# A change to a kernel

A Trainium2 kernel in raw Bass. Each change is traced through the code before it is run; then its result is given, and at the end why.

## The inputs

From the reference program:

~~~python
D_MODEL = 2048
BATCH = 1
SEQ = 256
DEPTH = 2
N_A_LAYERS = DEPTH // 2
N_B_LAYERS = DEPTH - N_A_LAYERS
RMS_EPS = 1e-6
L2_EPS = 1e-6
NEG_INF = -1e30
FORCE_SCORE = 1e4
GDN_QK_HEADS = 16
GDN_V_HEADS = 32
GDN_HEAD_DIM = 128
GDN_QK_DIM = GDN_QK_HEADS * GDN_HEAD_DIM
GDN_V_DIM = GDN_V_HEADS * GDN_HEAD_DIM
GDN_CONV_DIM = 2 * GDN_QK_DIM + GDN_V_DIM
GDN_CONV = 4
GDN_CHUNK = 64
GDN_IN_DIM = GDN_CONV_DIM + GDN_V_DIM + 2 * GDN_V_HEADS
NSA_HEADS = 16
NSA_KV_GROUPS = 4
NSA_HEADS_PER_GROUP = NSA_HEADS // NSA_KV_GROUPS
NSA_HEAD_DIM = 128
NSA_Q_DIM = NSA_HEADS * NSA_HEAD_DIM
NSA_IN_DIM = NSA_Q_DIM + 3 * NSA_HEADS
NSA_KV_DIM = 6 * NSA_KV_GROUPS * NSA_HEAD_DIM
CMP_BLOCK = 32
CMP_STRIDE = 16
CMP_HIDDEN = 256
SEL_BLOCK = 64
SEL_COUNT = 16
WINDOW = 512
Q_BLOCK = 128
SEL_RATIO = SEL_BLOCK // CMP_STRIDE
SEL_OVERLAP_W = (1.0, 2.0, 2.0, 2.0, 1.0)
FFN_HIDDEN = -(-8 * D_MODEL // (3 * 256)) * 256
kernel_name = "yoco_gdn_nsa_hybrid"
~~~

The reference program's inputs, by name, type and shape:

~~~text
x: float32 [1, 256, 2048]
mixer_norm_g: float32 [2, 2048]
ffn_norm_g: float32 [2, 2048]
ffn_w_gate_up: float32 [2, 2048, 11264]
ffn_w_down: float32 [2, 5632, 2048]
gdn_w_in: float32 [1, 2048, 12352]
gdn_conv_w: float32 [1, 4, 8192]
gdn_a_log: float32 [1, 32]
gdn_dt_bias: float32 [1, 32]
gdn_out_norm_g: float32 [1, 128]
gdn_w_out: float32 [1, 4096, 2048]
kv_norm_g: float32 [2048]
kv_w: float32 [2048, 3072]
cmp_pos: float32 [32, 128]
cmp_w1_k: float32 [4096, 256]
cmp_w2_k: float32 [256, 128]
cmp_w1_v: float32 [4096, 256]
cmp_w2_v: float32 [256, 128]
nsa_w_in: float32 [1, 2048, 2096]
nsa_w_out: float32 [1, 2048, 2048]
final_norm_g: float32 [2048]
~~~

## The kernel

This version passes the check below. Parts that the changes do not touch are left out, as marked.

~~~python
import concourse.bass as bass
from concourse import mybir
from contextlib import ExitStack
P = 128
SEQ, DM = 256, 2048
NT = SEQ // P
KT = DM // P
COLS = 512
CHK = 4
CHUNK = CHK * COLS
PIECE = CHUNK // 2
WS = 4
HEADS = 32
GROUPS = 8
# ... lines 15 to 23 left out
C_GDN = 16 * GROUPS
# ... lines 25 to 37 left out
MORE = 8 * (FBLK - 1)
RING = 6
O_FFN0 = 2 * B_FFN0
O_KV, O_CMP, O_ATT, O_FFN1 = [2 * b + MORE for b in (B_KV, B_CMP, B_ATT, B_FFN1)]
O_END = 2 * CHUNKS + 2 * MORE
def surplus(o):
    return MORE * ((o >= O_KV - 8) + (o >= O_END - 8))
K_ID, K_TRI, K_ONE = [P * i for i in range(3)]
K_EPS = 3 * P
K_NH = K_EPS + 1
K_EARLY = 3 * P + 16
K_CAP, K_STRT, K_M1, K_M1T, K_LV = [K_EARLY + P * i for i in range(5)]
K_I32 = K_LV + QUADS * 32
K_C1 = K_I32 + 32
K_D1 = K_C1 + 32
K_D0 = K_D1 + P
K_CD = K_D1 + 2 * P
K_CV = K_CD + NT * CB
K_SL = K_CV + NT * CB
K_END = K_SL + 16
A_CONV, A_GAIN = 0, GROUPS * 32
A_ALOG = A_GAIN + 5 * KT
A_DT = A_ALOG + HEADS
A_ONG = A_DT + HEADS
A_POS = A_ONG + 1
A_END = A_POS + CMPB
GW = 36
AW = 28
# ... lines 66 to 77 stand in the diff
            {16 + n + n // 2 * 2: ("z", n) for n in range(8)} | {18 + n + n // 2 * 2: ("out", n) for n in range(8)}
    slots, part, n = {}, None, 0
    for word in GDN_PIECES[it].split():
        if word.isdigit():
            slots[int(word)], n = (part, n), n + 1
        else:
            part, n = word.rstrip("0123456789"), int(word.lstrip("abcdefghijklmnopqrstuvwxyz") or 0)
    return slots
def gdn_accs():
# ... lines 87 to 93 stand in the diff
                turn = 1 - turn
            accs[it, part, n] = turn
    return accs
ACCS = gdn_accs()
def gdn_acc(it, part, n):
    return ACCS.get((it, part, n), 0) if isinstance(it, int) and it in GDN_PIECES else GDN_ACC.get(part, 0)
GDN_PAIR = {"gates1": 0, "gates1b": 0, "gates2": 0, "qk_t": 1, "ss": 1, "k_t": 0, "kkqk": 1, "v_t": 1, "v_t2": 1,
            "nw": 1, "ru": 0, "v0": 1, "s": 0, "ks": 1, "v1": 0, "o": 0, "o_t": 1}
for _lv in range(LEVELS):
    GDN_PAIR |= {f"y{_lv}": 0, f"t{_lv}": 1}
def gdn_table(which, text):
    return sorted([(int(hs), name, GDN_PAIR.get(name), which) for hs, *names in (line.split() for line in
                  text.strip().split("\n")) for name in names], key=lambda e: e[0])
SOLVE_STEPS = gdn_table(SOLVE, """
    0 y0
    1 t0
    2 u0 conv_v0a
    3 y1 conv_v0b
    4 t1
    5 u1 conv_v1a y2 strict conv_v1b
    7 silu_v t2 u2
    10 y3
    11 t3 u3
    13 y4
    14 t4
    15 u4 v_t2 y5
    16 t5 u5 nw
    18 ru
    19 v0
    20 s
    21 ks
    22 v1 fill
    23 o
    26 osum
# ... lines 128 to 149 stand in the diff
    7 dif
    9 qk_t conv_qk0a
    11 conv_qk0b conv_qk1a
    12 conv_qk1b
    16 silu_qk
    17 squares
    18 ss
    19 decay
    22 qkn
    23 v_t beta
    24 qk1
    25 kkqk
    28 k_t
    29 nr init masks""")
FIRST_STEPS = gdn_table(ONCE, """
    8 gates1
    10 gates1b
    13 gates2""") + gdn_table(PREP, """
    8 qk_t conv_qk0a conv_qk0b
    9 conv_qk1a
    11 conv_qk1b
    12 silu_qk
    14 squares
    17 ss fill factors qkn
    20 v_t dif k_t
    21 beta kkqk decay
    22 qk1 nr init
    23 masks""")
SOLVE_1 = gdn_table(SOLVE, """
    0 y0
    1 t0
    2 u0 conv_v0a
    3 y1 conv_v0b
    4 t1
    5 u1 conv_v1a y2 strict conv_v1b
    7 silu_v t2 u2
    10 y3
    11 t3 u3
# ... lines 188 to 192 left out
    19 v0
    21 s
    23 ks v1
    24 o fill osum
    27 oscale
    31 o_t""")
PREP_1 = gdn_table(PREP, """
    1 factors
    9 dif qk_t conv_qk0a
    11 conv_qk0b conv_qk1a
    13 conv_qk1b
    16 silu_qk
    17 squares decay
    18 ss
    21 qkn
    22 beta
    23 v_t
    25 qk1
    26 kkqk k_t
    28 nr init
    29 masks""")
SOLVE_7 = gdn_table(SOLVE, """
    0 y0
    1 t0
    2 u0 conv_v0a
    3 y1 conv_v0b
    4 t1
    5 u1 conv_v1a y2 strict conv_v1b
    7 silu_v t2 u2
    10 y3
    11 t3 u3
    13 y4
    14 t4
# ... lines 226 to 236 stand in the diff
    9 dif qk_t conv_qk0a
    11 conv_qk0b conv_qk1a
    15 conv_qk1b
    16 silu_qk squares
    18 decay ss
    21 qkn
    22 beta
    24 v_t qk1
    25 kkqk
    26 k_t nr init
    28 masks""")
# ... lines 248 to 254 stand in the diff
    return [(name, p, which) for h, name, p, which in table if h == hs]
def att_run(part, g, lo=0, hi=8):
    return [(part, g, n) for n in range(lo, hi)]
ATT_ORDER = [piece for part, g in (("q", 0), ("q", 1), ("q", 2), ("out", 0), ("q", 3), ("out", 1), ("out", 2), ("out", 3))
             for piece in att_run(part, g)]
ATT_COUNTS = (8, 12, 12, 12, 10, 10)
ATT_PIECES = [ATT_ORDER[sum(ATT_COUNTS[:it]):sum(ATT_COUNTS[:it + 1])] for it in range(len(ATT_COUNTS))]
ATT_BASE = [sum(len(p) for p in ATT_PIECES[:it]) for it in range(len(ATT_PIECES))]
ATT_PAIR = {"gates": 0, "gates_f": 0, "sc1a": 0, "sc0a": 1, "sc1b": 0, "sc0b": 1, "pt1a": 0, "pt0a": 1, "pva": 0,
            "ptc": 1, "pvc": 1, "pt1b": 0, "pt0b": 1, "pvb": 0, "o_t": 0, "q_t": 1}
def att_table(text):
    return [(int(at), name, ATT_PAIR.get(name)) for at, *names in (line.split() for line in text.strip().split("\n"))
            for name in names]
ATT_ONCE = att_table("""
    7 gates
    8 q_t gates_f""")
ATT_CHAIN_1 = att_table("""
    0 sc1a mx1a sc0a sc1b mx0a scc
    3 scs sc0b
    4 mx1b mx0b pt0a pt1a
    6 ptc
    7 pva
    8 pt1b pt0b
    9 pvc pvb
    12 o_t
    14 q_t""")
ATT_CHAIN_2 = att_table("""
# ... lines 282 to 311 left out
    15 q_t""")
ATT_CHAINS = {0: ATT_ONCE, 1: ATT_CHAIN_1, 2: ATT_CHAIN_2, 3: ATT_CHAIN_3, 4: ATT_CHAIN_4, KVG + 1: []}
def att_steps(it, at):
    return [(name, p, it if name == "q_t" or it == 0 else it - 1) for s, name, p in ATT_CHAINS[it]
            if s == at and not (name == "q_t" and it == KVG)]
class Phase:
    def __init__(self, start, lists, lo=0, hi=0, body=()):
        self.start, self.lo, self.hi = dict(start), lo, hi
        self.per = {k: sum(q == k for q, _ in body) for k in start}
        self.base, self.index = {}, {}
        n = dict(start)
        its = sorted([i for i in lists if i < lo]) + (["body"] if hi > lo else []) + sorted(i for i in lists if i >= hi)
        for i in its:
            self.base[i] = dict(n)
            seen = {k: 0 for k in n}
            self.index[i] = {}
            for pair, name in (body if i == "body" else lists[i]):
                self.index[i][name] = (pair, seen[pair])
                seen[pair] += 1
            times = hi - lo if i == "body" else 1
            n = {k: n[k] + times * seen[k] for k in n}
        self.end = n
    def before(self, name, it):
        key = it if isinstance(it, int) and it in self.base else "body"
        pair, at = self.index[key][name]
        value = self.base[key][pair] + at
        return value if key != "body" else (it - self.lo) * self.per[pair] + value
    def after(self, name, it):
# ... lines 340 to 346 stand in the diff
            uses.append((f"a{gdn_acc(it, part, n)}", f"{part}{n // 2}"))
        if part in ("qk", "v", "z") and n == 7:
            uses.append((f"a{gdn_acc(it, part, n)}", part))
        uses += [(f"x{p}", m) for m, p, _ in gdn_steps(key, hs) if p is not None]
    return uses
def ffn_uses(up, down):
    uses = [("a0", "gate"), ("a1", "up")] if up else []
    uses = [("a0", "m16"), ("a1", "m57")] if up and down else uses
    uses += [(f"a{k % 2}", f"down{k}") for k in range(4)] if down else []
    return uses + ([("x0", "hid_t")] if up else [])
def att_uses(it):
    uses, pieces = [], ATT_PIECES[it]
    for at in range(16):
        if at < len(pieces):
            part, g, n = pieces[at]
            if part == "q" and n == 7:
                uses.append((f"a{g % 2}", f"q{g}"))
            if part == "out" and n % 2:
                uses.append((f"a{n // 2 % 2}", f"out{g}{n // 2}"))
        uses += [(f"x{p}", f"{name}{g}") for name, p, g in att_steps(it, at) if p is not None]
    return uses
NORM_USES = [(f"x{r % 2}", f"norm{r}") for r in range(4)]
KV_TURNED = (0, 1, 2, 4)
KV_ORDER = ["k k k k", "k k k k", "k k c k c k c", "k c k k c k", "k c k c c k k", "k k k k"]
def kv_chunks():
    out, cmp_ = [], 0
    for s, kinds in enumerate(KV_ORDER):
        k = 0
        for kind in kinds.split():
            out.append(("kv", s, k) if kind == "k" else ("cmp", cmp_ // 4, cmp_ % 4))
            k, cmp_ = k + (kind == "k"), cmp_ + (kind == "c")
    return out
KV_CHUNKS = kv_chunks()
KV_AT = {chunk: i for i, chunk in enumerate(KV_CHUNKS)}
HID_AT, W2_AT = ("kv", 4, 3), ("kv", 5, 1)
BLOCKS0_HI, BLOCKS1_HI, HC_OUT = ("kv", 1, 2), ("kv", 3, 0), (("kv", 3, 1), ("kv", 4, 2))
BLOCKS_AT = ((("kv", 1, 1), ("kv", 1, 2), ("kv", 1, 3)), (("kv", 2, 2), ("kv", 2, 3), ("kv", 3, 0)))
# ... lines 384 to 390 stand in the diff
NORM2 = Phase(FFN0.end, {0: NORM_USES})
KV = Phase(NORM2.end, {0: KV_USES})
NORM3 = Phase(KV.end, {0: NORM_USES})
ATTN = Phase(NORM3.end, {it: att_uses(it) for it in range(KVG + 2)})
NORM4 = Phase(ATTN.end, {0: NORM_USES})
FFN1 = Phase(NORM4.end, {0: ffn_uses(True, False), 1: ffn_uses(True, True), FBLK - 1: ffn_uses(True, True),
                         FBLK: ffn_uses(False, True)}, 2, FBLK - 1, ffn_uses(True, True))
class Chain:
    def __init__(self, eng, semaphore):
        self.eng, self.sem, self.n, self.seen = eng, semaphore, 0, 0
    def link(self, instruction):
        instruction.then_inc(self.sem, 1)
        self.n, self.seen = self.n + 1, self.seen + 1
        self.eng.wait_ge(self.sem, self.n)
    def loop(self, lo, hi, per, body):
        base = self.n
        with self.eng.Fori(lo, hi) as it:
            self.n, self.seen = (it - lo) * per + base, 0
            body(it)
            assert self.seen == per, (self.seen, per)
        self.n = base + (hi - lo) * per
def build(nc, stream, consts, params, tails, w2, gfin, x, xt, out):
    f32, f32r = mybir.dt.float32, mybir.dt.float32r
    ALU, ACT, AX = mybir.AluOpType, mybir.ActivationFunctionType, mybir.AxisListType
    MUL, ADD, SUB = ALU.mult, ALU.add, ALU.subtract
    ds = bass.ds
    D_SC = float(P) ** -0.5
    ONE = dict(start=True, stop=True)
    ctx = ExitStack()
    rows_dram = nc.dram_tensor("gdn_rows", (GROUPS, 1024), f32, kind="Internal").ap()
# ... lines 421 to 426 left out
    with ctx:
# ... lines 428 to 430 left out
        A_HI, A_LO, B_HI, B_LO = (sb(n, [P, CHK * SEQ], f32r) for n in ("A_HI", "A_LO", "B_HI", "B_LO"))
# ... lines 432 to 437 left out
        GA, GP, CW, SM = sb("GA", [P, GROUPS * GW]), sb("GP", [P, GW]), sb("CW", [P, 32]), sb("SM", [P, 24])
# ... lines 439 to 485 left out
        BLOCKS = [((TR, UR), (NR, YQ)), ((A_HI, A_LO), (B_HI, B_LO))]
# ... lines 487 to 495 left out
        gfs = w(2 * 1024, DM)
        fin_junk, fin_parts = w(4 * 1024, NT * DM), SM[:, 8:16]
        (in_head, in_const, in_masks, sm_zero, x_first, tail_in, w2_in, fin_in, pad_zero, hi_ready, lo_ready, w_used, x_hi, sumsq, rstd, tail_hi, tail_lo,
         gate_abs, gate_exp, gate_ea, gate_ln, gate_g, gate_cum, gate_fac, rows_out, rows_in, conv_done, silu_done, sq_done, rb_done,
         qkn_done, qk1_done, cw_ready, gp_ready, dif_done, exp_done, n_ready, n_hi, n_strict, tu_fill, tu_ready, nc_done, nm_done, u_turned, u_ready, osq_done, osum_done,
         ors_done, o_scaled, act_hi, xp_done, xp_hi, xp_lo, mx_done, p_exp, sc_max, sc_exp, pc_ready,
         att_done, fin_mean, y_dve, y_act, out_done, dve_chain, pool_chain,
         t_done, m1_out, mix, silu_f, hid_done, z_step, z_hi, z_lo, act_lo, cmp_out, t0_done, h_t0) = (sem(n) for n in (
             "in_head in_const in_masks sm_zero x_first tail_in w2_in fin_in pad_zero hi_ready lo_ready w_used x_hi sumsq rstd tail_hi tail_lo "
             "gate_abs gate_exp gate_ea gate_ln gate_g gate_cum gate_fac rows_out rows_in conv_done silu_done sq_done rb_done "
             "qkn_done qk1_done cw_ready gp_ready dif_done exp_done n_ready n_hi n_strict tu_fill tu_ready nc_done nm_done u_turned u_ready osq_done osum_done "
             "ors_done o_scaled act_hi xp_done xp_hi xp_lo mx_done p_exp sc_max sc_exp pc_ready "
             "att_done fin_mean y_dve y_act out_done dve_chain pool_chain "
             "t_done m1_out mix silu_f hid_done z_step z_hi z_lo act_lo cmp_out t0_done h_t0").split())
        x_in = [sem(f"x_in{i}") for i in range(NT)]
        xt_in = [sem(f"xt_in{i}") for i in range(4)]
        raw_full = [sem(f"raw_full{i}") for i in range(RING)]
        acc_out = [sem(f"acc_out{i}") for i in range(2)]
        side_full = [sem(f"side_full{i}") for i in range(2)]
        c_out = [sem(f"c_out{i}") for i in range(NT)]
        side_out = [sem(f"side_out{i}") for i in range(2)]
        def wait_past(eng, semaphore, n):
            if not (isinstance(n, int) and n == 0):
                eng.wait_ge(semaphore, n)
        def gdn_c(it):
            counts = {n: len(gdn_slots(n)) for n in range(GROUPS + 2)}
            return sum(counts[n] for n in range(it)) if isinstance(it, int) else it * 32 + (counts[0] + counts[1] - 64)
        def gdn_pieces(it):
# ... lines 524 to 530 stand in the diff
            return {0: ob, FBLK: ob + 32 * FBLK - 40}[it] if isinstance(it, int) and it in (0, FBLK) else it * 32 + (ob - 16)
        def ffn_raw(base, it):
            return it * 24 + (2 * base - 8)
        def raw_at(base, it, wrap, kind, piece):
            if kind == "d" and wrap:
                tile, sem_, n = raw_piece(piece), raw_full[piece % RAWS], 4 * (FBLK - 1) + piece // RAWS + 1
                return tile, sem_, 16 * n + ffn_loads(base)
            s = piece % RING
            tile = RAW[:, s, :] if s < RAWS else raw_more[s - RAWS]
            n = it * 64 + (64 * (wrap - 1) + 16 * (piece // RING + 1))
            return tile, raw_full[s], n + (ffn_loads(base) if s < RAWS else 64 * (FBLK - 1) * (base == B_FFN1))
        def ffn_loads(base):
            return (2 * base + 16) * (16 // RAWS) - (32 * (FBLK - 1) if base == B_FFN1 else 0)
        def kv_done(*chunk):
            return O_KV + 2 * KV_AT[chunk] + 2
        def ffn_ahead(it, e):
            if e < 32:
                return FFN_OPS[e], 0
            last = isinstance(it, int) and it == FBLK - 1
            return (("d", e - 32, e - 32) if last else FFN_OPS[e - 32]), 1
        def att_act(g):
            return (TR, UR) if g % 2 else (A_HI, A_LO)
        def att_last(g):
            return O_ATT + 1 + [p for it in ATT_PIECES for p in it].index(("out", g, 7))
        def raw_piece(h):
            return RAW[:, h % RAWS, :]
        def products(pe, c, h, acc, hi, lo, first, last, base=0):
            pe.wait_ge(lo_ready, c + (h + 1))
# ... lines 559 to 583 left out
        def tail_tensor(pe, nth, n):
            wait_past(pe, side_out[0], n)
            pe.wait_ge(tail_lo, nth + 1)
            for kt in range(KT):
                both = (A_HI, A_LO)[kt // 8][:, kt % 8 * P:(kt % 8 + 1) * P]
# ... lines 589 to 621 left out
        def gdn_step_tensor(pe, name, p, g, it):
            if p is None:
                return
            wait_past(pe, side_out[p], GDN.before(name, it))
            dst = SIDE[p]
            kind, lv = name[0], int(name[1:]) if name[1:].isdigit() else None
            if name == "gates1":
                pe.wait_ge(in_const, 16)
                tail_tensor(pe, 0, GDN.before(name, it))
            elif name == "gates1b":
                tail_fold(pe, GDN.before(name, it), E)
# ... lines 633 to 642 left out
            elif name == "qk_t":
                pe.wait_ge(acc_out[gdn_acc(it, "qk", 7)], GDN.after("qk", it))
                turn(by_block(tokraw), p)
            elif name == "v_t":
                pe.wait_ge(acc_out[gdn_acc(it, "v", 7)], GDN.after("v", it))
# ... lines 648 to 698 left out
            elif name == "v0":
                gdn_done(pe, "ru", it)
                unit_products(p, UF, vb, 4)
            elif name == "s":
                gdn_done(pe, "v0", it)
# ... lines 704 to 706 left out
            elif name == "ks":
# ... lines 708 to 715 left out
            elif name == "v1":
                gdn_done(pe, "ks", it)
                unit_products(p, UF, vb[:, 512:1024], 4, 512)
            elif name == "o":
                gdn_done(pe, "v1", it)
# ... lines 721 to 726 left out
        def gdn_tensor(pe, it):
            c, pieces = gdn_c(it), gdn_pieces(it)
            first, last = (isinstance(it, int) and it == n for n in (0, GROUPS + 1))
            for hs in range(32):
                part, n, h = pieces.get(hs, (None, 0, 0))
                acc, k = gdn_acc(it, part, n), n // 2
                if part in ("out", "old"):
                    if n % 2 == 0:
                        pe.wait_ge(acc_out[acc], GDN.before(f"{part}{k}", it))
                    if n == 0 and isinstance(it, int) and it >= GROUPS:
                        gdn_done(pe, "o_t", it - 1)
                    products(pe, c, h, acc, *gdn_act(it - 2 if part == "out" else it - 3), True, True)
                    if n % 2 and k and last and part == "out":
                        norm_tensor(pe, NORM1, k - 1, (gdn_acc(it, part, n - 2), GDN.after(f"out{k - 1}", it)))
                elif part:
                    if n == 0:
                        wait_past(pe, acc_out[acc], GDN.before(part, it))
                    if n % 2 == 0 and first and part == "qk":
                        pe.wait_ge(x_first, k + 1)
                    products(pe, c, h, acc, X_HI, X_LO, k == 0, k == 3, 4 * k)
                for name, p, w_ in gdn_steps(it, hs):
                    gdn_step_tensor(pe, name, p, it - 1 if w_ == SOLVE else it, it)
            if last:
                norm_tensor(pe, NORM1, 3, (gdn_acc(it, "out", 7), GDN.after("out3", it)))
# ... lines 751 to 778 left out
        def last_products(pe, c):
            for t in range(NT):
                dst = ACC[1][:, t * COLS:(t + 1) * COLS]
                for h in (30, 31):
                    if t == 0:
                        pe.wait_ge(lo_ready, c + (h + 1))
                    for q in range(2):
                        at = (2 * (h % 2) + q) * SEQ + t * P
                        wh, wl = (b[:, h % WS, q * COLS:(q + 1) * COLS] for b in (W_HI, W_LO))
                        m = three(dst, B_HI[:, at:at + P], B_LO[:, at:at + P], wh, wl, h == 30 and q == 0, h == 31 and q == 1)
# ... lines 789 to 792 left out
        def ffn_tensor(pe, ph, ob, norm, it, nxt):
            c = ffn_c(ob, it)
            first = isinstance(it, int) and it == 0
            final_ = isinstance(it, int) and it == FBLK
# ... lines 797 to 803 left out
            for e in range(0 if first or final_ else 24):
# ... lines 805 to 811 left out
                if e == 1 and isinstance(it, int) and it == 1:
# ... lines 813 to 815 left out
            for k in range(0 if first else 4):
# ... lines 817 to 819 left out
                if k == (2 if isinstance(it, int) and it == FBLK - 1 else 3) and not final_:
# ... lines 821 to 825 left out
                for half in range(2):
                    products(pe, c, 24 + 2 * k + half, k % 2, *((B_HI, B_LO) if final_ else (A_HI, A_LO)), True, True)
# ... lines 828 to 978 left out
        def split_hi(act, c, h):
            if isinstance(c, int) and c + h >= O_END:
                return
            more = surplus(c + h) if isinstance(c, int) else 0
            act.wait_ge(raw_full[h % RAWS], (c - 2 * more if more else c) * (16 // RAWS) + 16 * (h // RAWS + 1))
            if not (isinstance(c, int) and c + h < WS):
# ... lines 985 to 1019 left out
        def act_in_scalar(act, p, n, used, gain=1.0, to=None):
            act.wait_ge(w_used, used)
            act.wait_ge(side_full[p], n)
            nc.scalar.activation((to or A_HI)[:, :], SIDE[p][:, :], ACT.Copy, scale=gain).then_inc(act_hi, 1)
        def pairs64(buf):
            return buf[:, :].rearrange("p (k two n) -> p k two n", two=2, n=64)
        def tail_scalar(act, nth, raw):
            act.wait_ge(tail_in, 16 * nth + 16)
            for half, buf in enumerate((A_HI, A_LO)):
                i = nc.scalar.activation(pairs64(buf)[:, :, 0, :], units(raw[:, half * 512:half * 512 + 512], 64), ACT.Copy)
            i.then_inc(tail_hi, 1)
        def gdn_step_scalar(act, name, p, g, it, used):
            n = GDN.after(name, it) if p is not None else None
# ... lines 1033 to 1070 left out
            elif name == "silu_v":
# ... lines 1072 to 1077 left out
            elif name == "fill":
                nc.scalar.activation(units(TR[:, :])[:, :, 1::2], every(K_ID)[:, :, 1::2], ACT.Copy).then_inc(tu_fill, 1)
            elif name == "qk1":
                act.wait_ge(qkn_done, g + 1)
                if not (isinstance(it, int) and it == 0):
                    gdn_done(act, "ks", it)
# ... lines 1084 to 1128 left out
                    i = nc.scalar.activation(band(TR[:, :], 2, 64)[:, :, 0:64], band(SIDE[p][:, :], 0, 64)[:, :, 0:64],
                                             ACT.Copy, scale=-1.0)
                i.then_inc(side_out[p], 1)
            elif kind == "u":
                act.wait_ge(u_turned, g * LEVELS + (lv + 1))
                if lv < QUADS - 1:
                    for r in range(4):
                        i = nc.scalar.activation(units(UQ[:, :], 32)[32 * r:32 * r + 32, :, :], quad(UF, r), ACT.Copy)
                elif lv == QUADS - 1:
                    nc.scalar.activation(UB[:, :].rearrange("p (u a n) -> p u a n", a=2, n=32), odd(units(UF)), ACT.Copy)
                    i = nc.scalar.activation(UR[:, :], UF, ACT.Copy)
                elif lv == QUADS:
                    for q in range(2):
                        i = nc.scalar.activation(quad(UR[:, :], 2 * q, 2 * q + 1), quad(UF, 2 * q, 2 * q + 1), ACT.Copy)
                else:
                    i = nc.scalar.activation(band(UR[:, :], 0, 64)[:, :, 64:P], band(UF, 0, 64)[:, :, 64:P], ACT.Copy)
                i.then_inc(u_ready, 1)
            elif name == "v0":
                take_out(act, p, n, VN[:, 0:512], SIDE[p][:, 0:512])
            elif name == "s":
                take_out(act, p, n, S, SIDE[p][:, 0:512])
            elif name == "v1":
                take_out(act, p, n, VN[:, 512:1024], SIDE[p][:, 0:512])
            elif name == "osum":
                gdn_done(act, "o", it)
                nc.scalar.activation(UF, ES, ACT.Square).then_inc(osq_done, 1)
            elif name == "o_t":
                act_in_scalar(act, p, n, used, ong_col, to=gdn_act(g)[0])
# ... lines 1157 to 1165 stand in the diff
                part, n, h = pieces.get(hs, (None, 0, 0))
                if first and hs == 4:
                    squares(act, 0, None, [junk, junk])
                    act.wait_ge(in_const, 16)
                    tail_scalar(act, 0, tailraw)
                if part in ("qk", "v", "z") and n == 7:
                    act.wait_ge(w_used, c + (h + 1))
                    if first:
                        act.wait_ge(rstd, 1)
                    if part == "z":
                        wait_past(act, o_scaled, LATE_Z if isinstance(it, int) and it == GROUPS else it)
                        stripe_out(gdn_acc(it, part, n), zs, rstd_c, ACT.Silu)
                    else:
                        stripe_out(gdn_acc(it, part, n), tokraw, rstd_c)
                if part == "out" and n % 2 and n > 1 and last:
                    norm_scalar(act, NORM1, 1, n // 2 - 1, 1)
                for name, p, w_ in gdn_steps(it, hs):
                    gdn_step_scalar(act, name, p, it - 1 if w_ == SOLVE else it, it, a_free)
                if held is not None:
                    split_hi(act, c, held)
                held = h + WS if part and hs in HI_HELD and not first and not last else None
                if part and held is None:
                    split_hi(act, c, h + WS)
            if last:
                norm_scalar(act, NORM1, 1, 3, 1)
                squares(act, 1, GDN.end, [junk, junk])
        def stripe_squares(act, ph, k):
            act.wait_ge(acc_out[k % 2], ph.after(f"down{k}", FBLK))
# ... lines 1194 to 1216 left out
        def ffn_scalar(act, ph, base, ob, it, nrm, nxt):
            c = ffn_c(ob, it)
            first, last, final_ = (isinstance(it, int) and it == n for n in (0, FBLK - 1, FBLK))
# ... lines 1220 to 1236 left out
            for e in range(0 if first or final_ else 24):
# ... lines 1238 to 1241 left out
                if e == 1 and isinstance(it, int) and it == 1:
                    take_out(act, 0, ph.after("hid_t", 0), hid_t)
                    act.wait_ge(side_out[0], ph.after("hid_t", 0))
                    nc.scalar.activation(A_HI[:, :], hid_t, ACT.Copy).then_inc(act_hi, 1)
            for k in range(0 if first else 4):
# ... lines 1247 to 1250 left out
                if k == (2 if last else 3) and not final_:
                    take_out(act, 0, ph.after("hid_t", it), hid_t)
                    if last:
                        act.wait_ge(side_out[0], ph.after("hid_t", it))
                        nc.scalar.activation(B_HI[:, :], hid_t, ACT.Copy).then_inc(act_hi, 1)
# ... lines 1256 to 1267 left out
            if not final_:
                act.wait_ge(w_used, c + 32)
                act.wait_ge(side_out[0], ph.after("hid_t", it))
                nc.scalar.activation(A_HI[:, :], hid_t, ACT.Copy).then_inc(act_hi, 1)
# ... lines 1272 to 1377 left out
        def split_lo(dve, c, h):
            if isinstance(c, int) and c + h >= O_END:
# ... lines 1380 to 1403 left out
        def act_in_vector(dve, p, nth, gain=None, to=None):
            dve.wait_ge(act_hi, nth)
            to_hi, to_lo = to or (A_HI, A_LO)
# ... lines 1407 to 1412 left out
        def tail_vector(dve, nth, raw):
            dve.wait_ge(tail_hi, nth + 1)
            for half, buf in enumerate((A_HI, A_LO)):
# ... lines 1416 to 1472 left out
        def gdn_step_vector(dve, link, name, p, g, it):
            n = GDN.after(name, it) if p is not None else None
# ... lines 1475 to 1534 left out
            elif name == "strict":
# ... lines 1536 to 1544 left out
            elif kind == "u":
# ... lines 1546 to 1549 left out
                for r, c in {4: ((1, 0), (3, 2)), 5: ((2, 0), (2, 1), (3, 0), (3, 1))}.get(lv, ()):
# ... lines 1551 to 1560 left out
            elif name == "ks":
# ... lines 1562 to 1572 left out
            elif name == "osum":
# ... lines 1574 to 1576 left out
            elif name == "oscale":
                if isinstance(it, int) and it == GROUPS:
                    dve.wait_ge(acc_out[gdn_acc(it, "z", 7)], GDN.after("z", it))
# ... lines 1580 to 1584 left out
        def gdn_vector(dve, link, it):
            c, pieces = gdn_c(it), gdn_pieces(it)
            first, last = (isinstance(it, int) and it == n for n in (0, GROUPS + 1))
            held = None
            for hs in range(32):
                part, n, h = pieces.get(hs, (None, 0, 0))
                if first and hs == 5:
                    dve.wait_ge(in_const, 16)
                    tail_vector(dve, 0, tailraw)
                if part in ("out", "old") and n % 2:
                    add_to_h(dve, c + (h + 1), gdn_acc(it, part, n), n // 2)
                    if part == "out" and n > 1 and last:
                        norm_vector(dve, NORM1, 1, n // 2 - 1, 1)
                for name, p, w_ in gdn_steps(it, hs):
                    gdn_step_vector(dve, link, name, p, it - 1 if w_ == SOLVE else it, it)
                if held is not None:
                    split_lo(dve, c, held)
                held = h + WS if part and hs in LO_HELD and not first and not last else None
                if part and held is None:
                    split_lo(dve, c, h + WS)
            if last:
                norm_vector(dve, NORM1, 1, 3, 1)
        def ffn_lo(dve, ph, base, ob, it, e):
# ... lines 1608 to 1613 left out
            else:
                src = {"13": t13, "24": t24}.get(kind, raw)
# ... lines 1616 to 1661 left out
        def ffn_vector(dve, ph, base, ob, norm, it, hi0, nxt, link=None):
            c = ffn_c(ob, it)
            first, final_ = (isinstance(it, int) and it == n for n in (0, FBLK))
# ... lines 1665 to 1688 left out
            for e in range(0 if first or final_ else 24):
                if e == 20:
                    hid_lo(it, A_HI, A_LO)
# ... lines 1692 to 1704 left out
            for k in range(0 if first else 4):
# ... lines 1706 to 1726 left out
                if k == 2 and isinstance(it, int) and it == FBLK - 1:
                    hid_lo(FBLK, B_HI, B_LO)
# ... lines 1729 to 1805 left out
        def att_step_vector(dve, link, name, p, g, it):
# ... lines 1807 to 1863 left out
            elif name == "o_t":
                act_in_vector(dve, p, g + (GROUPS + FBLK + 1), to=att_act(g))
# ... lines 1866 to 1890 left out
        def _(sp):
# ... lines 1892 to 1914 left out
            def feed(first, end, more=0):
                with sp.Fori(2 * first // RAWS, 2 * end // RAWS) as i:
# ... lines 1917 to 1919 left out
            def feed_ffn(base, ob):
# ... lines 1921 to 1926 left out
                for p in range(24):
                    next_piece(1, p, p - RAWS + 1 if p < RAWS else free[p])
                with sp.Fori(2, FBLK) as it:
                    for p in range(24):
                        next_piece(it, p, free[p])
                for p in range(8):
                    sp.wait_ge(lo_ready, ffn_c(ob, FBLK) + 24 + (free[p] if p < RAWS else p - RAWS + 1))
                    load_piece(base + C_FFN - 4 + p // 2, p)
            feed(RAWS, B_FFN0 + 8)
            feed_ffn(B_FFN0, O_FFN0)
            feed(B_KV, B_KV + 8, MORE)
            sp.wait_ge(w_used, O_KV)
            sp.wait_ge(sumsq, 6)
            sp.dma_start(w2s, w2).then_inc(w2_in, 16)
            sp.dma_start(tailraw2, tails[:, KT * 64:]).then_inc(tail_in, 16)
            feed(B_KV + 8, B_FFN1 + 8, MORE)
            feed_ffn(B_FFN1, O_FFN1)
            sp.dma_start(gfs, gfin).then_inc(fin_in, 16)
            for t, half, by_act, by_dve in ((0, 0, 2, 0), (0, 1, 0, 2), (1, 0, 0, 3), (1, 1, 3, 4)):
                cols = slice(half * 1024, (half + 1) * 1024)
                if by_act:
                    sp.wait_ge(y_act, by_act)
                if by_dve:
                    sp.wait_ge(y_dve, by_dve)
                sp.dma_start(out[t * P:(t + 1) * P, cols], hn[:, t, cols]).then_inc(out_done, 16)
            sp.wait_ge(out_done, 16 * 4)
        @block.tensor
        def _(pe):
# ... lines 1955 to 1962 stand in the diff
            ffn_tensor(pe, FFN0, O_FFN0, NORM1, 0, None)
            pe.wait_ge(z_lo, 2)
            ffn_tensor(pe, FFN0, O_FFN0, NORM1, 1, None)
            with pe.Fori(2, FBLK - 1) as it:
                ffn_tensor(pe, FFN0, O_FFN0, NORM1, it, None)
            ffn_tensor(pe, FFN0, O_FFN0, NORM1, FBLK - 1, None)
            ffn_tensor(pe, FFN0, O_FFN0, NORM1, FBLK, NORM2)
            kv_tensor(pe)
            for it in range(KVG + 2):
                att_tensor(pe, it)
            ffn_tensor(pe, FFN1, O_FFN1, NORM4, 0, None)
            pe.wait_ge(z_lo, 4)
            ffn_tensor(pe, FFN1, O_FFN1, NORM4, 1, None)
            with pe.Fori(2, FBLK - 1) as it:
                ffn_tensor(pe, FFN1, O_FFN1, NORM4, it, None)
            ffn_tensor(pe, FFN1, O_FFN1, NORM4, FBLK - 1, None)
            ffn_tensor(pe, FFN1, O_FFN1, NORM4, FBLK, None)
        @block.scalar
        def _(act):
            act.wait_ge(sm_zero, 1)
            nc.scalar.activation(SM[:, 23:24], SM[:, 22:23], ACT.Copy)
            act.wait_ge(in_head, 16)
            for r in range(4):
                first_scalar(act, r)
                split_hi(act, 0, r)
# ... lines 1988 to 1995 stand in the diff
            ffn_scalar(act, FFN0, B_FFN0, O_FFN0, 0, 2, None)
            ffn_scalar(act, FFN0, B_FFN0, O_FFN0, 1, 2, None)
            with act.Fori(2, FBLK - 1) as it:
                ffn_scalar(act, FFN0, B_FFN0, O_FFN0, it, 2, None)
            ffn_scalar(act, FFN0, B_FFN0, O_FFN0, FBLK - 1, 2, None)
            ffn_scalar(act, FFN0, B_FFN0, O_FFN0, FBLK, 2, (NORM2, 2, 2))
            kv_scalar(act)
            tail_scalar(act, 1, tailraw2)
            for it in range(KVG + 2):
                att_scalar(act, it)
            ffn_scalar(act, FFN1, B_FFN1, O_FFN1, 0, 4, None)
            ffn_scalar(act, FFN1, B_FFN1, O_FFN1, 1, 4, None)
            with act.Fori(2, FBLK - 1) as it:
                ffn_scalar(act, FFN1, B_FFN1, O_FFN1, it, 4, None)
            ffn_scalar(act, FFN1, B_FFN1, O_FFN1, FBLK - 1, 4, None)
            ffn_scalar(act, FFN1, B_FFN1, O_FFN1, FBLK, 4, None)
        @block.vector
        def _(dve):
            chain = Chain(dve, dve_chain)
            dve.memset(SM[:, :], 0.0).then_inc(sm_zero, 1)
            dve.memset(cin[:, :, 0:3], 0.0)
            dve.memset(YQ[:, :].bitcast(f32), 0.0).then_inc(pad_zero, 1)
            dve.wait_ge(pad_zero, 1)
            dve.wait_ge(sm_zero, 1)
            dve.wait_ge(in_head, 16)
            for r in range(4):
                first_vector(dve, r)
# ... lines 2023 to 2029 stand in the diff
            ffn_vector(dve, FFN0, B_FFN0, O_FFN0, NORM1, 0, GROUPS, None)
            ffn_vector(dve, FFN0, B_FFN0, O_FFN0, NORM1, 1, GROUPS, None)
            with dve.Fori(2, FBLK - 1) as it:
                ffn_vector(dve, FFN0, B_FFN0, O_FFN0, NORM1, it, GROUPS, None)
            ffn_vector(dve, FFN0, B_FFN0, O_FFN0, NORM1, FBLK - 1, GROUPS, None)
            ffn_vector(dve, FFN0, B_FFN0, O_FFN0, NORM1, FBLK, GROUPS, (NORM2, 2, 2))
            kv_vector(dve)
            tail_vector(dve, 1, tailraw2)
            for it in range(KVG + 2):
                att_vector(dve, chain.link, it)
            done = GROUPS + FBLK + KVG
            ffn_vector(dve, FFN1, B_FFN1, O_FFN1, NORM4, 0, done, None)
            ffn_vector(dve, FFN1, B_FFN1, O_FFN1, NORM4, 1, done, None)
            with dve.Fori(2, FBLK - 1) as it:
                ffn_vector(dve, FFN1, B_FFN1, O_FFN1, NORM4, it, done, None)
            ffn_vector(dve, FFN1, B_FFN1, O_FFN1, NORM4, FBLK - 1, done, None)
            ffn_vector(dve, FFN1, B_FFN1, O_FFN1, NORM4, FBLK, done, None, chain.link)
        @block.gpsimd
        def _(pool):
            chain = Chain(pool, pool_chain)
            pool.wait_ge(in_const, 16)
            rstd_pool(pool, chain.link, 0)
            with pool.Fori(1, GROUPS + 1) as it:
                gdn_pool(pool, it)
            for nth in range(1, 4):
                rstd_pool(pool, chain.link, nth)
            for t in range(NT):
# ... lines 2057 to 2059 left out
def constants():
# ... lines 2061 to 2077 left out
    for t in range(NT):
        tok = (t * P + i)[:, None]
        key = np.arange((t + 1) * P)[None]
        if t == NT - 1:
            K[:, K_D1:K_D1 + 2 * P] = np.where(key <= tok, tok - key, FAR)
# ... lines 2083 to 2090 left out
def layout(inputs):
# ... lines 2092 to 2106 left out
    for it in range(GROUPS + 2):
        slots = gdn_slots(it)
        for part, n in (slots[hs] for hs in sorted(slots) if slots[hs][1] % 2 == 0):
            kts = [2 * n]
            if part == "qk":
# ... lines 2112 to 2115 left out
            elif part == "z":
                put(chunked(win, kts, 4 * QK + COLS * min(it, GROUPS - 1)))
# ... lines 2118 to 2141 left out
    for part, g, n in (piece for it in ATT_PIECES for piece in it if piece[2] % 2 == 0):
# ... lines 2143 to 2147 left out
    for g in range(GROUPS):
# ... lines 2149 to 2181 left out
~~~

## The check

Each version is built for the chip and then run in the instruction-level simulator with its race detector on. The run must end, and the outputs must be finite and agree with the reference within bounds. A version can fail by a data race, a semaphore race, a deadlock, NaN or inf, wrong values, a read of memory that it has not written, or a refusal by the build. The simulator fills memory that was never written with NaN and refuses most reads of bytes that still belong to an earlier tile.

## Change 1, to the kernel above

~~~diff
--- before.py
+++ after.py
@@ -66,12 +66,15 @@
 PREP, SOLVE, OUT, ONCE = "prep", "solve", "out", "once"
 GDN_ACC = {"qk": 1, "v": 0, "z": 1}
 LATE_Z = GROUPS - 1
+EDGE = LATE_Z - 1
+OWN = (0, 1, EDGE, LATE_Z, GROUPS, GROUPS + 1)
 PIECES_0 = "qk 0 1 2 3 4 6 7 8 v 9 10 11 12 13 14 15 16 z 17 18 20 21 23 25 27 29"
 PIECES_1 = "qk 0 1 2 3 4 5 6 7 v 8 9 10 11 12 13 14 15 z 16 18 20 22 25 28 29 30"
-PIECES_7 = "qk 0 1 2 3 4 5 6 7 v 8 9 10 11 12 13 14 16 out 18 20 25 30"
-PIECES_8 = "old4 0 1 2 3 z 4 5 6 8 9 10 11 12 out 13 14 15 16 18 19 20 26"
+PIECES_6 = "qk 0 1 2 3 4 5 6 7 v 8 9 10 11 12 13 14 15 z 16 17 20 21 24 26 28 30 out 19 23"
+PIECES_7 = "qk 0 1 2 3 4 5 6 7 v 8 9 10 11 12 13 14 15 old2 16 18 20 22 23 25 out 27 30"
+PIECES_8 = "old2 0 1 2 3 4 5 z 6 7 8 9 10 11 12 13 out 14 15 16 17 18 19 20 26"
 PIECES_9 = "out 0 1 2 3 4 5 6 7"
-GDN_PIECES = {0: PIECES_0, 1: PIECES_1, LATE_Z: PIECES_7, GROUPS: PIECES_8, GROUPS + 1: PIECES_9}
+GDN_PIECES = {0: PIECES_0, 1: PIECES_1, EDGE: PIECES_6, LATE_Z: PIECES_7, GROUPS: PIECES_8, GROUPS + 1: PIECES_9}
 def gdn_slots(it):
     if it not in GDN_PIECES:
         return {n: ("qk", n) for n in range(8)} | {8 + n: ("v", n) for n in range(8)} | \
@@ -87,7 +90,7 @@
     accs, turn = {}, 0
     for it in sorted(GDN_PIECES):
         slots = gdn_slots(it)
-        if it == LATE_Z:
+        if it == EDGE:
             turn = 0
         for part, n in (slots[hs] for hs in sorted(slots)):
             if n == 0 or (part in ("out", "old") and n % 2 == 0):
@@ -128,22 +131,26 @@
     27 oscale
     31 o_t""")
 LAST_STEPS = gdn_table(SOLVE, """
-    0 y0 t0 u0 conv_v0a
-    2 y1 t1 u1 conv_v0b
-    3 y2 strict
-    4 t2 u2 conv_v1a
+    0 y0
+    1 t0 u0 conv_v0a
+    2 y1 conv_v0b
+    3 t1 u1
+    4 y2 strict conv_v1a
+    5 t2 u2 conv_v1b
     6 y3
-    7 t3 u3 conv_v1b silu_v
+    7 t3 u3 silu_v
     8 y4
     9 t4 u4
     10 v_t2 y5
     11 t5
     12 u5 nw
     13 ru
-    14 v0 s
-    15 ks
-    16 v1 o
-    18 osum oscale
+    14 v0
+    15 s
+    16 ks
+    17 v1
+    18 o osum
+    19 oscale
     20 o_t""")
 PREP_STEPS = gdn_table(PREP, """
     1 factors
@@ -226,11 +233,12 @@
     15 u4 v_t2 y5
     16 t5 u5 nw
     18 ru
-    19 v0
-    21 s ks
-    23 v1 fill o
-    24 osum
-    25 oscale
+    20 v0
+    21 s
+    22 ks
+    23 v1 fill
+    25 o osum
+    26 oscale
     30 o_t""")
 PREP_7 = gdn_table(PREP, """
     1 factors
@@ -248,7 +256,7 @@
 HI_HELD = ()
 LO_HELD = (1, 2, 4, 6, 14)
 def gdn_steps(it, hs):
-    table = {0: FIRST_STEPS, 1: SOLVE_1 + PREP_1, LATE_Z: SOLVE_7 + PREP_7, GROUPS: LAST_STEPS,
+    table = {0: FIRST_STEPS, 1: SOLVE_1 + PREP_1, EDGE: SOLVE_STEPS + PREP_STEPS, LATE_Z: SOLVE_7 + PREP_7, GROUPS: LAST_STEPS,
              GROUPS + 1: []}.get(it) if isinstance(it, int) else None
     if table is None:
         table = SOLVE_STEPS + PREP_STEPS
@@ -340,7 +348,7 @@
         return self.before(name, it) + 1
 def gdn_uses(it):
     uses, slots = [], gdn_slots(it)
-    key = it if it in (0, 1, LATE_Z, GROUPS, GROUPS + 1) else None
+    key = it if it in OWN else None
     for hs in range(32):
         part, n = slots.get(hs, (None, 0))
         if part in ("out", "old") and n % 2:
@@ -384,7 +392,7 @@
 KV_USES = [(f"a{_k % 2}", f"kv{_k}") for _k in range(6)] + \
     [("x0", "kv_t0"), ("x0", "kv_t2"), ("x0", "hid_t"), ("x0", "kv_t4"), ("x1", "kv_t1"), ("x1", "w2")]
 ZERO = {"a0": 0, "a1": 0, "x0": 0, "x1": 0}
-GDN = Phase(ZERO, {i: gdn_uses(i) for i in (0, 1, LATE_Z, GROUPS, GROUPS + 1)}, 2, LATE_Z, gdn_uses(2))
+GDN = Phase(ZERO, {i: gdn_uses(i) for i in OWN}, 2, EDGE, gdn_uses(2))
 NORM1 = Phase(GDN.end, {0: NORM_USES})
 FFN0 = Phase(NORM1.end, {0: ffn_uses(True, False), 1: ffn_uses(True, True), FBLK - 1: ffn_uses(True, True),
                          FBLK: ffn_uses(False, True)}, 2, FBLK - 1, ffn_uses(True, True))
@@ -524,7 +532,7 @@
             slots = gdn_slots(it if isinstance(it, int) else 2)
             return {hs: (*slots[hs], h) for h, hs in enumerate(sorted(slots))}
         def gdn_act(g):
-            return (B_HI, B_LO) if isinstance(g, int) and g == GROUPS - 2 else (A_HI, A_LO)
+            return (B_HI, B_LO) if isinstance(g, int) and g in (EDGE - 1, LATE_Z) else (A_HI, A_LO)
         def gdn_done(eng, name, it):
             eng.wait_ge(side_out[GDN_PAIR[name]], GDN.after(name, it))
         def ffn_c(ob, it):
@@ -1157,9 +1165,9 @@
         def gdn_scalar(act, it):
             c, pieces = gdn_c(it), gdn_pieces(it)
             first, last = (isinstance(it, int) and it == n for n in (0, GROUPS + 1))
-            a_part = "old" if isinstance(it, int) and it == GROUPS else "out"
+            a_part = "old" if isinstance(it, int) and it in (LATE_Z, GROUPS) else "out"
             a_free = c + max([h + 1 for part, n, h in pieces.values() if part == a_part] or [16])
-            if isinstance(it, int) and it == LATE_Z:
+            if isinstance(it, int) and it == EDGE:
                 a_free = c
             held = None
             for hs in range(32):
@@ -1955,8 +1963,9 @@
             gdn_tensor(pe, 0)
             pe.wait_ge(pad_zero, 1)
             gdn_tensor(pe, 1)
-            with pe.Fori(2, LATE_Z) as it:
+            with pe.Fori(2, EDGE) as it:
                 gdn_tensor(pe, it)
+            gdn_tensor(pe, EDGE)
             gdn_tensor(pe, LATE_Z)
             gdn_tensor(pe, GROUPS)
             gdn_tensor(pe, GROUPS + 1)
@@ -1988,8 +1997,9 @@
             gdn_scalar(act, 0)
             act.wait_ge(pad_zero, 1)
             gdn_scalar(act, 1)
-            with act.Fori(2, LATE_Z) as it:
+            with act.Fori(2, EDGE) as it:
                 gdn_scalar(act, it)
+            gdn_scalar(act, EDGE)
             gdn_scalar(act, LATE_Z)
             gdn_scalar(act, GROUPS)
             gdn_scalar(act, GROUPS + 1)
@@ -2023,7 +2033,8 @@
                 split_lo(dve, 0, r)
             gdn_vector(dve, chain.link, 0)
             gdn_vector(dve, chain.link, 1)
-            chain.loop(2, LATE_Z, 13, lambda it: gdn_vector(dve, chain.link, it))
+            chain.loop(2, EDGE, 13, lambda it: gdn_vector(dve, chain.link, it))
+            gdn_vector(dve, chain.link, EDGE)
             gdn_vector(dve, chain.link, LATE_Z)
             gdn_vector(dve, chain.link, GROUPS)
             gdn_vector(dve, chain.link, GROUPS + 1)
~~~

### Trace

1. The hunks in order.
   - Piece tables: new `EDGE` = 6 and `OWN`, a new `PIECES_6`, and rewritten `PIECES_7` and `PIECES_8`.
   - `gdn_accs`: the reset `turn = 0` moves from iteration 7 to 6.
   - `LAST_STEPS` and `SOLVE_7` get new slots, and `gdn_steps` gets an entry for 6.
   - `gdn_uses` and `Phase GDN`: iteration 6 has its own list, and the body covers 2..5. This sets the expected counts of `acc_out[0..1]` and `side_out[0..1]`.
   - `gdn_act`: groups 5 and 7 use B_HI/B_LO, the others A_HI/A_LO.
   - `gdn_scalar`: `a_free` changes for 6 and 7.
   - Three engine loops end at `EDGE`, followed by an unrolled call for 6.

2. Does the stream still hold the same number of pieces? Iterations 0 and 1 take 24 each, and 2..5 take 4*32 = 128. Iteration 6 takes 8+8+8+2 = 26, iteration 7 takes 8+8+6+2 = 24, iteration 8 takes 6+8+8 = 22, and iteration 9 takes 8. The sum is 256. The old sum is 24+24+160+20+20+8 = 256. `gdn_c` is a sum of the counts, and for symbolic `it` it is `it*32 - 16`: 48 at 2 and 176 at 6, which equals 24+24+128. The counts agree.

3. Are all output products present? `out` at 6 gives n = 0, 1 of group 4, and `old2` at 7 gives n = 2..7 of group 4 (`it - 3`). `out` at 7 gives n = 0, 1 of group 5, and `old2` at 8 the rest. `out` at 8 is group 6, and at 9 group 7. Each group is complete.

4. Can `o_t` overwrite an activation still being read? Group 5 is turned in iteration 6 into B, while group 4 stays in A. Group 6 is turned in iteration 7 into A: `a_free` is `c + 22`, since `old` holds h = 16..21, so the wait covers the last reader of group 4. Group 7 is turned in iteration 8 into B with `a_free = c + 6`, which covers the six `old` pieces of group 5. Whether something else aliases B early stands in omitted lines. Among the printed users the waits suffice.

5. Which accumulator does each piece use? The code is `if n == 0 or (part in ("out", "old") and n % 2 == 0): turn = 1 - turn`, then `accs[it, part, n] = turn`. By hand for iteration 6, starting with turn = 0:
   - slots 0..7, qk: turn 1.
   - slots 8..15, v: turn 0.
   - slot 16, z n=0: turn 1; slot 17, z n=1: 1.
   - slot 19, out n=0: turn 0.
   - slot 20, z n=2: no toggle, so 0; slot 21, z n=3: 0.
   - slot 23, out n=1: 0.
   - slots 24, 26, 28, 30, z n=4..7: 0.

   Thus `gdn_acc(6, "z", 0)` is 1 and `gdn_acc(6, "z", 7)` is 0. The steady body also interleaves z and out, but it takes z = 1 and out = 0 from `GDN_ACC`, without a running turn. Iteration 6 is in `GDN_PIECES`, so it uses the table.

6. Do iterations 7 and 8 have the same split? In 7, qk, v, old and out follow each other as whole runs, with out after the last old. In 8, old, z and out are also contiguous. Neither splits z. Of the tabled iterations, only iteration 6 places out inside z.

7. What does the use list record for z at 6? `uses.append((f"a{gdn_acc(it, part, n)}", part))` runs at `n == 7`, so z is entered under `a0`. Out's pair is entered at slot 23, also under `a0`. The list in accumulator terms is qk a1, v a0, out0 a0, z a0.

8. What does TensorE wait for before its first z piece? The lines are `if n == 0:` `wait_past(pe, acc_out[acc], GDN.before(part, it))`. `acc` comes from n = 0, so the semaphore is `acc_out[1]`. `before("z", 6)` is the base of `a0` plus z's index in `a0`.
   - Iteration 0 (qk 1, v 0, z 1): a0 gains 1, a1 gains 2.
   - Iteration 1 (qk 0, v 1, z 0): a0 gains 2, a1 gains 1. Totals are 3 and 3.
   - Iterations 2..5: each adds v and four out pairs to a0 (5), and qk and z to a1 (2). Totals at 6 are a0 = 23 and a1 = 11.
   - z's index in a0 at iteration 6 is 2, after v and out0. So `before` = 25.

   TensorE therefore waits at slot 16 for `acc_out[1] >= 25`.

9. Can `acc_out[1]` reach 25? It is at 11 on entering iteration 6. The evacuation of qk there makes it 12. v goes to accumulator 0, and out0 has not been issued. Later evacuations of accumulator 1 need products that TensorE issues after this wait. In a passing schedule the `before`/`after` numbers equal the evacuation counts, so no extra increments exist to fill a gap of 13. The value stays at 12.

10. Could another engine get past and release it? ScalarE and VectorE run iteration 6 in slot order. ScalarE's z evacuation waits for `w_used` at `c + (h + 1)` and for z products, which TensorE has not made. VectorE's `add_to_h` for out0 needs products of slots 19 and 23. Both stop behind TensorE, and the weight stream stops as its slots are no longer freed. The cycle is closed.

11. Would a race on the mixed accumulator come earlier? z pieces 2..7 would accumulate on top of out's partial result in accumulator 0, and slot 24 would write there without waiting for VectorE's read of out0. Both lie after slot 16 and are never reached.

12. The schedule tables, briefly. In `SOLVE_7`, `o` moves to slot 25, behind `qk1` at 24. The printed ScalarE waits of `qk1` cover `ks`, not `o`, and the body of `o` is omitted. This happens in iteration 7, beyond the stop. `LAST_STEPS` keeps its dependence order, and `oscale` at 19 comes after z ends at 13.

13. Could the build object first? `chain.loop(2, EDGE, 13, ...)` keeps its per-trip count and body. `Phase` finds every name, and no operand changes kind. None of these prevents building.

14. Weighing: the wait in step 8 is unreachable on every schedule, and it is met before any wrong z product or shared-accumulator access. The ordering of `o` in iteration 7 is only a possibility and later. The forecast is a hang in iteration 6, with TensorE at its first z piece.

Verdict before the run: it deadlocks (chance of passing: 3 in 100).

### Result

The version deadlocked.

~~~text
DeadlockException: Deadlock detected!
simulate(): machine quiescent with 13 timeline(s) still parked — deadlock:
  Core 0: PE waits for ACT, ACT waits for PE.
  The program has branches, so an instruction said to be still to come may never run.
  Core 0: PE is stuck at I-2940 (EventSemaphore, just before kernel.py:572): acc_out1 (Sem190) is 12 and must be >= 25. ACT I-10605 (Activation, kernel.py:1000) would add 1, but comes 96 instructions after I-10470, where ACT is stuck; 45 more instructions would add to it.
  Core 0: ACT is stuck at I-10470 (Activation, kernel.py:1137): side_full1 (Sem192) is 86 and must be >= 87. PE I-2963 (Matmult, kernel.p
~~~

## Trying a fix

Steps 5 to 9 found it: PE's `acc_out1` is 12 and must be >= 25, because `out` flips `turn` inside z. ACT is parked at `side_full1`, 86 against 87; its line is cut. A repair must keep all z pieces on accumulator 1 and `out` on 0.

~~~diff
--- before.py
+++ after.py
@@ -71,7 +71,7 @@
 PIECES_0 = "qk 0 1 2 3 4 6 7 8 v 9 10 11 12 13 14 15 16 z 17 18 20 21 23 25 27 29"
 PIECES_1 = "qk 0 1 2 3 4 5 6 7 v 8 9 10 11 12 13 14 15 z 16 18 20 22 25 28 29 30"
-PIECES_6 = "qk 0 1 2 3 4 5 6 7 v 8 9 10 11 12 13 14 15 z 16 17 20 21 24 26 28 30 out 19 23"
-PIECES_7 = "qk 0 1 2 3 4 5 6 7 v 8 9 10 11 12 13 14 15 old2 16 18 20 22 23 25 out 27 30"
-PIECES_8 = "old2 0 1 2 3 4 5 z 6 7 8 9 10 11 12 13 out 14 15 16 17 18 19 20 26"
+PIECES_6 = "qk 0 1 2 3 4 5 6 7 v 8 9 10 11 12 13 14 15 z 16 17 20 21 24 26 28 30 out 18 19 22 23"
+PIECES_7 = "qk 0 1 2 3 4 5 6 7 v 8 9 10 11 12 13 14 15 old4 16 18 20 22 out 23 25 27 30"
+PIECES_8 = "old4 0 1 2 3 z 6 7 8 9 10 11 12 13 out 14 15 16 17 18 19 20 26"
 PIECES_9 = "out 0 1 2 3 4 5 6 7"
 GDN_PIECES = {0: PIECES_0, 1: PIECES_1, EDGE: PIECES_6, LATE_Z: PIECES_7, GROUPS: PIECES_8, GROUPS + 1: PIECES_9}
@@ -91,5 +91,5 @@
     for it in sorted(GDN_PIECES):
         slots = gdn_slots(it)
-        if it == EDGE:
+        if it == LATE_Z:
             turn = 0
         for part, n in (slots[hs] for hs in sorted(slots)):
@@ -100,5 +100,5 @@
 ACCS = gdn_accs()
 def gdn_acc(it, part, n):
-    return ACCS.get((it, part, n), 0) if isinstance(it, int) and it in GDN_PIECES else GDN_ACC.get(part, 0)
+    return ACCS.get((it, part, n), 0) if isinstance(it, int) and it in GDN_PIECES and it != EDGE else GDN_ACC.get(part, 0)
 GDN_PAIR = {"gates1": 0, "gates1b": 0, "gates2": 0, "qk_t": 1, "ss": 1, "k_t": 0, "kkqk": 1, "v_t": 1, "v_t2": 1,
             "nw": 1, "ru": 0, "v0": 1, "s": 0, "ks": 1, "v1": 0, "o": 0, "o_t": 1}
~~~

With `GDN_ACC`, z at 6 waits for `acc_out[1] >= 12`. Two hidden faults are mended too: `layout` puts pieces in pairs, but z split out's pair; and 26 pieces make `gdn_c(7)` 202, which breaks `h % WS`, as `WS` is 4. Counts 28, 24, 20 give 204, 228, 248 and still sum to 256. Left-out lines remain the risk: `old` in `layout` at 7, aliases of B, and `o` after `qk1` in `SOLVE_7`. Chance of passing: 73 in 100.

The patched version passed the check.

The run confirms that the patched version ends with right values; it was not run on a chip. The patch cures the fault: z at 6 waits on the accumulator that it uses. The numbers 1 for z and 0 for `out` were one choice, not the only one: z needs a single accumulator for all its pieces, and no `out` piece may take that accumulator while z is unfinished. Iteration 1 keeps all of z on accumulator 0. It gives up the change's split of two `out` pieces at 6 and six `old` at 7, for four and four. The pairing and count hunks were not tested alone, and that GDN products index by `h % WS` was a guess at left-out lines.

## Why change 1 failed

A semaphore and its target must describe one accumulator. `gdn_tensor` takes the semaphore from the piece at `n == 0`, while `gdn_uses` files the target at `n == 7`. Before the change the interleaved body used the fixed `GDN_ACC`, and the tabled iterations kept z unbroken. The wait is unsatisfiable, which the Trainium skill's page on debugging hangs names as a usual cause, so a chip would hang too (not run).

The trace in hindsight. Steps 5 to 9 decided it, and their arithmetic holds. Step 10 is loose: ACT stops before the z evacuation that it discusses, likely at the copy after `t5` at slot 16. Steps 2 and 3 compare sums and completeness only. They do not ask whether the two pieces of a chunk stay adjacent, as the even-`n` loop in `layout` suggests, or whether each iteration's count keeps the ring index `h % RAWS` of `split_hi` in step with the stream. No run separated these two points. Step 4 left possible aliases of B to omitted lines, and step 12 rested partly on the omitted body of `o`. The patched version keeps `qk1` at 24 and `o` at 25 in iteration 7, and the simulator accepted that order. Step 11's mixing of z and out was never reached; in iteration 6 of the patched version z keeps accumulator 1 and out keeps 0.

To carry over. When a loop trip is peeled into a table that allots accumulators by a running toggle, check that every piece of one accumulation gets the same accumulator, and that the piece that waits and the piece that files the use name the same semaphore.
